# Bidirectional delta-rule recurrence layer, then differential attention layer, with residuals

A Trainium2 kernel in Tile, and a series of changes to it. Each change is traced through the code, then its result is given.

The kernel runs in phases that pass their results through DRAM scratch tensors in `S`: `phase1` projects the tokens in groups, `phase2` runs a chunked recurrence in two directions, `readout` and `project1` join the layers, `attention` works through eight heads of sixteen query tiles, and `finish` applies the last output product. Large products split each operand into a high and a low F32R part and accumulate three matmuls per slice in PSUM. `phase2` and `attention` are software pipelines of Python generators: every loop trip advances several generators by a few steps, and `in_order` keeps each compute engine's instructions in the order in which the code issued them. Tiles come from pools with a fixed number of slots per name, and the scheduler derives semaphores and slot releases from the reads and writes that are traced. In `phase2` the scores run `LEAD = 9` steps ahead of the chain that consumes them, and the triangular inverse for each four steps is issued after the last of their scores.

## The inputs

The reference program's inputs, by name, type and shape:

~~~text
x: float32 [1, 2048, 1024]
c: float32 [1, 1024]
ctx: float32 [1, 256, 1024]
c_ctx: float32 [1024]
ada_w: float32 [2, 1024, 3072]
ada_b: float32 [2, 3072]
norm_g: float32 [2, 1024]
rw_in: float32 [1, 1024, 4352]
rw_mu: float32 [1, 3328]
rw_w0: float32 [1, 2, 1024]
rw_w2: float32 [1, 2, 64, 1024]
rw_a0: float32 [1, 2, 1024]
rw_a2: float32 [1, 2, 64, 1024]
rw_kk: float32 [1, 1024]
rw_ka: float32 [1, 1024]
rw_rk: float32 [1, 16, 64]
rw_gn_g: float32 [1, 1024]
rw_gn_b: float32 [1, 1024]
rw_out: float32 [1, 1024, 1024]
da_in: float32 [1, 1024, 4096]
da_qn: float32 [1, 64]
da_kn: float32 [1, 64]
da_lam: float32 [1, 4, 64]
da_subln: float32 [1, 128]
da_out: float32 [1, 1024, 1024]
~~~

## The kernel

This version passes the check below. Parts that the changes do not touch are left out, as marked.

~~~python
import itertools
import math
from contextlib import ExitStack, contextmanager
import numpy as np
import concourse.bass as bass
import concourse.tile as tile
from concourse import mybir
from concourse.masks import make_identity
F32 = mybir.dt.float32
F32R = mybir.dt.float32r
I32 = mybir.dt.int32
AF = mybir.ActivationFunctionType
ALU = mybir.AluOpType
AX = mybir.AxisListType
PSUM = bass.MemoryType.PSUM
DRAM = bass.MemoryType.DRAM
D = 1024
NCTX = 256
NLAT = 2048
T = NCTX + NLAT
KT = 8
CH = 64
NCH = T // CH
NPAIR = 8
HALF_DECAY = 0.5 * math.exp(-0.5)
LAM_INIT = 0.8 - 0.6 * math.exp(-0.3)
RSQRT_SEED = float(0x5F3759DF)
def bcast(ap, dim, n):
    ap = ap.unsqueeze(dim)
    shape = list(ap.shape)
    shape[dim] = n
    return ap.broadcast_to(shape)
# ... lines 33 to 35 left out
def in_order(k, *engines):
# ... lines 37 to 40 left out
    for ins in k.nc.cur_bb.bb.instructions[start:]:
        if ins.engine in engines:
            if ins.engine in last:
                k.tc.add_manual_dep(
# ... lines 45 to 48 left out
def rsqrt_steps(k, pool, s, n, tag, out=None, spread=None):
    nc = k.nc
    p = s.shape[0]
    y = pool.tile([p, n], F32, name=f"{tag}_y")
    t = pool.tile([p, n], F32, name=f"{tag}_t")
# ... lines 54 to 64 left out
def rsqrt(*args, **kwargs):
    for y in rsqrt_steps(*args, **kwargs):
        pass
    return y
def split_evac(k, dst_h, dst_l, ps):
    k.nc.scalar.copy(dst_h, ps)
    k.nc.vector.tensor_tensor(dst_l, ps, dst_h.bitcast(F32), op=ALU.subtract)
VEC_A = [("ada_b", 0, 24), ("ada_b", 1, 24), ("norm_g", 0, 8), ("norm_g", 1, 8), ("rw_mu", 0, 26),
         ("rw_w0", 0, 16), ("rw_a0", 0, 16)]
VEC_B = [("rw_kk", 0, 8), ("rw_ka", 0, 8), ("rw_rk", 0, 8), ("rw_gn_g", 0, 8), ("rw_gn_b", 0, 8),
         ("c", 0, 8), ("c_ctx", None, 8), ("da_subln", 0, 1)]
def setup(k, st):
    nc, tc, I = k.nc, k.tc, k.I
    con = st.enter_context(tc.tile_pool(name="con", bufs=1))
    k.con = con
    ident = con.tile([128, 128], F32, name="ident")
    make_identity(nc, ident)
    k.ident = ident
    with tc.tile_pool(name="p0", bufs=1) as p0, tc.tile_pool(name="p0w", bufs=3) as p0w, \
            tc.tile_pool(name="p0ps", bufs=2, space=PSUM) as pps:
        vecs = []
        for tag, lst in (("va", VEC_A), ("vb", VEC_B)):
            rows = p0.tile([128, 128], F32, name=f"rows_{tag}")
# ... lines 88 to 97 left out
            ps = pps.tile([128, 512], F32, name="ps")
            nc.tensor.transpose(ps[:, :128], rows, ident)
            v = con.tile([128, 128], F32, name=tag)
# ... lines 101 to 106 left out
        cv = con.tile([128, KT, 2], F32, name="cv")
        k.cv = cv
        th = p0.tile([128, KT], F32, name="th")
# ... lines 110 to 113 left out
    k.mod = [con.tile([128, 24, 2], F32, name=f"mod{layer}") for layer in range(2)]
def modulation(k, layer, lo, hi, width, weights, acc, row, bank):
    nc = k.nc
    spot = lambda c: (slice(32 * (c % 4), 32 * (c % 4) + 2), c // 4)
# ... lines 118 to 140 left out
def gate_rows(k, layer, which, pool, psum, name):
    nc = k.nc
    ones = pool.tile([128, 128], F32, name="ones")
    nc.vector.memset(ones, 1.0)
    out = pool.tile([128, D], F32, name=name)
    for half in range(2):
        ps = psum()
        for j in range(4):
            dg = pool.tile([128, 128], F32, name="dg", bufs=2)
            c = 16 + 4 * half + j
            nc.vector.tensor_scalar(dg, k.ident, k.mod[layer][:, c, which:which + 1], None, op0=ALU.mult)
            nc.tensor.matmul(ps[:, j * 128:(j + 1) * 128], ones, dg, start=(j == 0), stop=True, skip_group_check=True)
        nc.scalar.copy(out[:, 512 * half:512 * half + 512], ps)
    return out
def norm_rows(k, pool, x, junk):
    nc = k.nc
    ss = pool.tile([128, 1], F32, name="nm_ss")
# ... lines 158 to 177 left out
GROUPS = (
# ... lines 179 to 181 left out
)
def src_rows(k, t0, n):
    if t0 < NCTX:
        return k.I["ctx"][0, t0:t0 + n, :]
    return k.I["x"][0, t0 - NCTX:t0 - NCTX + n, :]
def phase1(k):
    nc, tc, I, S = k.nc, k.tc, k.I, k.S
    vec = k.vec
    with ExitStack() as st:
        pool = lambda name, bufs, **kw: st.enter_context(tc.tile_pool(name=name, bufs=bufs, **kw))
# ... lines 192 to 198 left out
        def cvec(name, like):
            return c1.tile([128, like.shape[1]], F32, name=name)
        def derived(name, src, a, b):
            t = cvec(name, src)
            nc.vector.tensor_scalar(t, src, a, b, op0=ALU.mult, op1=ALU.add)
            return t
# ... lines 205 to 214 left out
        bd = c1.tile([128, 128], F32, name="bd")
# ... lines 216 to 218 left out
        bd2 = c1.tile([128, 2], F32, name="bd2")
# ... lines 220 to 222 left out
        smask = c1.tile([128, 13, 64], F32, name="smask")
# ... lines 224 to 227 left out
        for d in range(2):
            e = c1.tile([128, 12, 65], F32, name=f"E1_{d}")
            nc.vector.memset(e[:, :, 0:1] if d == 0 else e[:, :, 64:65], 1.0)
            E1s.append(e)
        bank = lambda pool, name: lambda: pool.tile([128, 512], F32, name=name)
        mmb, msb, uqb = bank(mm, "mmps"), bank(ms, "msps"), bank(uq, "uqps")
        v3 = lambda t: t.rearrange("p (a b) -> p a b", b=64)
        def prepare(i, pool, share):
            x = pool.tile([128, D], F32, name="x")
            nc.sync.dma_start(out=x, in_=src_rows(k, 128 * i, 128))
            h = pool.tile([128, KT, 128], F32, name="ht")
# ... lines 239 to 244 left out
        hH = hp.tile([128, KT, 772], F32R, name="hH")
        hL = hp.tile([128, KT, 772], F32R, name="hL")
        with tc.tile_pool(name="p1a", bufs=3) as wa, tc.tile_pool(name="p1f", bufs=7) as xf:
            first = [prepare(i, xf, 4) for i in range(7)]
            acc = [uqb()]
            for j, _ in enumerate(modulation(k, 0, 0, 4, 4, lambda: wa.tile([128, 2048], F32, name="ada"), acc,
                                             lambda: wa.tile([2, 512], F32, name="modrow"), msb)):
# ... lines 252 to 264 left out
        def load_group(g):
            ew, loads, zeros, segs = GROUPS[g]
            for kt in range(KT):
                raw = (xp.tile([128, D], F32, name="x") if kt % 2 == 0 else
                       xp.tile([128, KT, 128], F32, name="ht").rearrange("p a b -> p (a b)"))
# ... lines 270 to 277 left out
        def weights():
            for col in columns:
                wr = wp.tile([128, KT, 128], F32, name="wr", bufs=1)
                nc.sync.dma_start(out=wr, in_=I["rw_in"][0][:, col:col + 128].rearrange("(a p) c -> p a c", p=128))
                wH = wp.tile([128, KT, 128], F32R, name="wH")
                wL = wp.tile([128, KT, 128], F32R, name="wL")
                split_evac(k, wH, wL, wr)
                ready.append((col, wH, wL))
                return
        def project(col):
            at, wH, wL = ready.pop()
            assert at == col
            weights()
            acc = [mmb() for _ in blocks]
            for kt in range(KT):
                for wt, ht, last in ((wH, hH, False), (wH, hL, False), (wL, hH, True)):
                    for a, (b0, b1) in zip(acc, blocks):
                        nc.tensor.matmul(a[:, :b1 - b0], wt[:, kt, :], ht[:, kt, b0:b1],
                                         start=(kt == 0 and wt is wH and ht is hH), stop=(kt == KT - 1 and last))
            return acc
        def shifted(acc, mi, name, bufs=None):
            U = up.tile([128, 772], F32, name="U")
            for a, (b0, b1) in zip(acc, blocks):
                nc.scalar.copy(U[:, b0:b1], a[:, :b1 - b0])
            m = up.tile([128, 768], F32, name=name, bufs=bufs)
            at = 0
            for c0, _, n in segs:
                sl = slice(at, at + n)
                nc.gpsimd.tensor_tensor(m[:, sl], U[:, c0 - 1:c0 - 1 + n], U[:, c0 + 1:c0 + 1 + n], op=ALU.add)
                nc.scalar.activation(U[:, c0:c0 + n], U[:, c0:c0 + n], AF.Copy, scale=omu[:, mi:mi + 1])
                nc.vector.scalar_tensor_tensor(m[:, sl], m[:, sl], hmu[:, mi:mi + 1], U[:, c0:c0 + n],
                                               op0=ALU.mult, op1=ALU.add)
                at += n
            return m
        def streams(d, g, p, pc, thw, tha, kk, km, rm, uks):
# ... lines 313 to 320 left out
            E2 = up.tile([128, 12, 64], F32, name="E2", bufs=1)
            nc.scalar.activation(E2, c3, AF.Exp, scale=-1.0)
            nc.vector.tensor_copy(k.dec[:, d, 12 * g:12 * g + 12, p], E1[:, :, 64] if d == 0 else E1[:, :, 0])
            QR = up.tile([128, 12, 2, 64], F32, name="QR")
            BK = up.tile([128, 12, 2, 64], F32, name="BK")
            nc.vector.tensor_tensor(QR[:, :, d, :], v3(kk), excl, op=ALU.mult)
            nc.vector.tensor_tensor(QR[:, :, 1 - d, :], v3(rm), incl, op=ALU.mult)
            uk = up.tile([128, 768], F32, name="uk")
# ... lines 329 to 339 left out
        def lora_weights(p):
            cs = slice(p * 128, (p + 1) * 128)
            w2 = wp.tile([128, 4, 128], F32, name="w2r", bufs=1)
            for j, (nm, d) in enumerate((("rw_w2", 0), ("rw_w2", 1), ("rw_a2", 0), ("rw_a2", 1))):
                for half in range(2):
                    nc.sync.dma_start(out=w2[half * 64:half * 64 + 64, j, :], in_=I[nm][0, d, :, cs])
            w2H = wp.tile([128, 4, 128], F32R, name="w2H", bufs=1)
            w2L = wp.tile([128, 4, 128], F32R, name="w2L", bufs=1)
            split_evac(k, w2H, w2L, w2)
            w2s.append((w2H, w2L))
        pending = iter(())
        for g in range(len(GROUPS)):
            ew, _, _, segs = GROUPS[g]
            blocks = ((0, 386), (386, ew))
            gs = slice(768 * g, 768 * g + 768)
            nxt = list(range(6 * g + 7, min(6 * g + 13, T // 128)))
            lora_weights(0)
            if g == 0:
                weights()
            else:
                load_group(g)
            lora = {}
            for j, nm in enumerate(("w", "a")):
                acc = project(4 * D + 128 * j)
                if j == 1:
                    next(pending, None)
                m = shifted(acc, 24 + j, "km" if j == 0 else "rm")
                if nm == "w":
                    nc.scalar.activation(m, m, AF.Tanh)
                for d in range(2):
                    s = sp.tile([128, 768], F32R, name=f"st_{nm}{d}")
                    me, other = (slice(0, 64), slice(64, 128)) if d == 0 else (slice(64, 128), slice(0, 64))
                    nc.scalar.copy(s[me], m[me])
                    nc.vector.tensor_tensor(s[other], m[me], s[me].bitcast(F32), op=ALU.subtract)
                    lora[(nm, d)] = s
            def lora_out(d, j, w2H, w2L, p):
                nm, bias = (("w", hw0), ("a", ha0))[j]
                dst = up.tile([128, 768], F32, name=f"th{nm}", bufs=2)
# ... lines 378 to 386 left out
            for p in range(NPAIR):
# ... lines 388 to 391 left out
                sq = up.tile([128, 768], F32, name="kt", bufs=1)
# ... lines 393 to 404 left out
                ss = up.tile([128, 12], F32, name="ss")
                nc.vector.tensor_scalar(ss, ps[:, :12], 1e-12, None, op0=ALU.add)
                rsb = up.tile([128, 12, 64], F32, name="kt", bufs=1)
# ... lines 408 to 411 left out
                kk = up.tile([128, 768], F32, name="kk", bufs=1)
# ... lines 413 to 424 left out
                sg = up.tile([128, 772], F32, name="sg", bufs=1)
# ... lines 426 to 429 left out
                if p % 2 == 0:
                    vtok = up.tile([128, 6, 2, 2, 64], F32, name="vtok", bufs=1)
# ... lines 432 to 448 left out
                streams(1, g, p, pc, thw[1], tha[1], kk, km, rm, uks)
                def bonus(p, pc, uks, rm, vm, sg, gs, segs):
                    nc.vector.tensor_tensor(uks[0], uks[0], uks[1], op=ALU.add)
                    nc.vector.scalar_tensor_tensor(uks[0], rm, rkv[:, pc], uks[0], op0=ALU.mult, op1=ALU.mult)
                    yield
                    bv = vm
                    for b in range(2):
                        ps = msb()
                        bs = slice(384 * b, 384 * b + 384)
                        nc.tensor.matmul(ps[:, :384], bd, uks[0][:, bs], start=True, stop=True)
                        nc.vector.tensor_tensor(bv[:, bs], ps[:, :384], vm[:, bs], op=ALU.mult)
                    at = 0
                    for c0, t0, n in segs:
                        sl = slice(at, at + n)
                        nc.vector.scalar_tensor_tensor(bv[:, sl], bv[:, sl], hgb[:, pc], sg[:, c0:c0 + n],
                                                       op0=ALU.add, op1=ALU.mult)
                        nc.scalar.activation(sg[:, c0:c0 + n], sg[:, c0:c0 + n], AF.Copy, scale=hgg[:, pc])
                        nc.sync.dma_start(out=S["sgg"][:, p, t0:t0 + n], in_=sg[:, c0:c0 + n])
                        at += n
                    nc.sync.dma_start(out=S["bv"][:, p, gs], in_=bv)
                    yield
# ... lines 470 to 472 left out
ORDER = (list(range(NCH)), list(range(NCTX // CH - 1, -1, -1)) + list(range(NCH - 1, NCTX // CH - 1, -1)))
def causal_masks(k, pool):
    nc = k.nc
    mk = pool.tile([128, 2, 2, 64], F32, name="causal")
    nc.vector.memset(mk, 1.0)
    for d in range(2):
        for slot in range(2):
            strict = slot == d
            for half in range(2):
                v = mk[half * 64:half * 64 + 64, d, slot]
                step = 1 if d == 0 else -1
                nc.gpsimd.affine_select(out=v, in_=v, pattern=[[step, 64]], base=-1 if strict else 0,
                                        channel_multiplier=-step, compare_op=ALU.is_ge, fill=0.0)
    return mk
def phase2(k):
    nc, tc, S = k.nc, k.tc, k.S
    ident = k.ident
    LO, HI = slice(0, 64), slice(64, 128)
    LEAD = 9
    with ExitStack() as st:
        pool = lambda name, bufs, **kw: st.enter_context(tc.tile_pool(name=name, bufs=bufs, **kw))
        c2 = pool("p2c", 1)
        kp = pool("p2k", 2)
        pb = pool("p2pb", LEAD // 2 + 2)
        rp = pool("p2r", 3)
        rs = pool("p2rs", 2)
        ip = pool("p2i", 1)
# ... lines 500 to 502 left out
        Xs = [c2.tile([128, 16, 64], F32, name=f"X{d}") for d in range(2)]
        U = c2.tile([128, 32, 64], F32, name="U")
        Tt = c2.tile([128, 32, 32], F32, name="Tt")
        Dg = c2.tile([128, 32, 32], F32, name="Dg")
        brow = (LO, HI)
        krow = (HI, LO)
        f2 = lambda ap: ap.rearrange("p a b -> p (a b)")
        ji = "p i j -> p j i"
        wide = [128, NPAIR, 2, 64]
        ring = lambda name, n: [c2.tile(wide, F32, name=f"{name}{i}") for i in range(n)]
        LAs, LBs, BAs, BBs = ring("LA", LEAD + 1), ring("LB", LEAD + 1), ring("BA", 2), ring("BB", 2)
        def load(s):
            d, n = s % 2, ORDER[s % 2][s // 2]
            LA, LB = LAs[s % (LEAD + 1)], LBs[s % (LEAD + 1)]
            BA, BB = BAs[s % 2], BBs[s % 2]
            for t, nm, rows in ((BA, "bk", LO), (LA, "qr", LO), (BB, "bk", HI), (LB, "qr", HI)):
                nc.sync.dma_start(out=t[rows], in_=S[nm][d, n, rows])
            return LA, LB, BA, BB
        def scores(d, par, loaded, A32, E, Pb):
            LA, LB, BA, BB = loaded
            yield LA, LB, Pb
            br, kr = brow[d], krow[d]
            for ab in range(2):
                L, B = ((LA, BA), (LB, BB))[ab]
                for q in range(2):
                    ps = sc.tile([128, 4, 2, 64], F32, name="scps")
# ... lines 529 to 535 left out
                    for blk in range(2):
                        r = slice(br.start + 32 * blk, br.start + 32 * blk + 32)
                        nc.scalar.copy(A32[r, :, c0:c0 + 4].rearrange("p t c -> p c t"),
                                       ps[r, :, d, 32 * blk:32 * blk + 32])
                    e, ec = (slice(0, 32), slice(32, 64)) if d == 0 else (slice(96, 128), slice(0, 32))
                    nc.scalar.copy(E[e, c0:c0 + 4, :], ps[e, :, d, ec])
                    nc.vector.tensor_tensor(L[krow[ab], prs], ps[kr], bcast(mk[kr, d], 1, 4), op=ALU.mult)
                    nc.vector.tensor_tensor(Pb[br, h0:h0 + 4], ps[br, :, 1 - d], bcast(mk[br, d, 1 - d], 1, 4),
                                            op=ALU.mult)
                    yield
        def invert(A32):
            N = ip.tile([128, 32, 32], F32, name="N", bufs=2)
            nc.vector.transpose(N[LO], A32[LO])
            nc.vector.transpose(N[HI].rearrange(ji), A32[HI])
            nc.gpsimd.affine_select(out=N, in_=N, pattern=[[1, 32], [-1, 32]], base=-1, channel_multiplier=0,
                                    compare_op=ALU.is_ge, fill=0.0)
            for m in range(1, 31):
                t = ip.tile([128, 31 - m, m], F32, name="rank1")
                nc.gpsimd.tensor_tensor(t, bcast(N[:, m + 1:32, m], 2, m), bcast(N[:, m, 0:m], 1, 31 - m), op=ALU.mult)
                nc.gpsimd.tensor_tensor(N[:, m + 1:32, 0:m], N[:, m + 1:32, 0:m], t, op=ALU.subtract)
            nc.gpsimd.memset(N.rearrange("p i j -> p (i j)")[:, 0:1024:33], -1.0)
            return N
        def unpack(N):
            lanes = lambda g: slice(32 * g, 32 * g + 32)
            nc.vector.transpose(Tt[lanes(0)].rearrange(ji), N[lanes(0)].rearrange(ji))
            yield
            nc.vector.transpose(Tt[lanes(3)].rearrange(ji), N[lanes(3)])
            yield
            nc.vector.transpose(Dg[LO].rearrange(ji), N[LO])
            yield
            nc.vector.transpose(Dg[HI].rearrange(ji), N[HI].rearrange(ji))
            yield
        parts = ((slice(0, 32), slice(32, 64), slice(32, 64)), (slice(96, 128), slice(64, 96), slice(0, 32)))
        def join_rows(E, par):
            cs = slice(16 * par, 16 * par + 16)
            ps = ch.tile([128, 16, 32], F32, name="chps")
            for h in range(16):
                c = 16 * par + h
                for e, m, uc in parts:
                    nc.tensor.matmul(ps[m, h], E[e, c], Tt[e, c], start=(h == 0), stop=True, skip_group_check=True)
            for e, m, uc in parts:
                nc.scalar.copy(Tt[m, cs], ps[m])
        def join(par):
            cs = slice(16 * par, 16 * par + 16)
            for g in range(4):
                r = slice(32 * g, 32 * g + 32)
                nc.vector.tensor_scalar(U[r, cs, 32 * (g % 2):32 * (g % 2) + 32], Dg[r, cs], -1.0, None,
                                        op0=ALU.mult)
            yield
            ps = ch.tile([128, 16, 32], F32, name="chps")
            for h in range(16):
                c = 16 * par + h
                for e, m, uc in parts:
                    nc.tensor.matmul(ps[e, h], Tt[m, c], U[m, c, uc], start=(h == 0), stop=True, skip_group_check=True)
            for e, m, uc in parts:
                nc.scalar.copy(U[e, cs, uc], ps[e])
            yield
        def load_keys(q):
            d, n = q % 2, ORDER[q % 2][q // 2]
            t = kp.tile(wide, F32, name="BK")
            nc.sync.dma_start(out=t, in_=S["bk"][d, n])
            return t
        def new_rx(i, d):
            RX = rp.tile([128, 16, 64], F32, name="RX")
            n = ORDER[d][i]
            rows = S["v"][64 * n:64 * n + 64].rearrange("t (h v) -> t h v", v=64)
            nc.sync.dma_start(out=RX[HI, 0:8], in_=rows[:, 0:8])
            nc.sync.dma_start(out=RX[LO, 8:16], in_=rows[:, 8:16])
            return RX
        def turned(BK, KB):
            for q in range(2):
                ps = sc.tile([128, 4, 128], F32, name="scps")
# ... lines 608 to 611 left out
        def chain(i, d, par, prep, KB):
# ... lines 613 to 617 left out
            RS = rs.tile([128, 16, 64], F32, name="RS")
# ... lines 619 to 623 left out
            for ab in range(2):
                ps = xo.tile([128, 8, 64], F32, name="xops")
                px.append(ps)
                L = (LA, LB)[ab]
# ... lines 628 to 633 left out
            pa = ch.tile([128, 8, 64], F32, name="chps")
# ... lines 635 to 642 left out
            pS = ch.tile([128, 8, 64], F32, name="chps")
# ... lines 644 to 652 left out
            for ab in range(2):
                rows = brow[ab]
                hs = slice(8 * ab, 8 * ab + 8)
                if not last:
                    nc.vector.tensor_tensor(RXi[rows, hs], pS[rows], RXi[rows, hs], op=ALU.add)
                    nc.vector.tensor_tensor(RXn[rows, hs], RXi[rows, hs], bcast(k.dec[rows, d, n], 2, 64), op=ALU.mult)
                nc.scalar.copy(RS[kr, hs], px[ab][kr])
            nc.sync.dma_start(out=S["o"][d, 64 * n:64 * n + 64].rearrange("t (h v) -> t h v", v=64), in_=RS[kr])
            yield
        nq = 2 * getattr(k, "nchunk", NCH)
        prep, tiles, loaded, keys = {}, {}, {}, {}
        none = iter(())
        step = lambda g: next(g, None)
        loaded[0] = load(0)
        for i in range(2):
            for t in BAs[i], LAs[i]:
                nc.vector.memset(t[HI], 0.0)
            for t in BBs[i], LBs[i]:
                nc.gpsimd.memset(t[LO], 0.0)
            if i == 0:
                mk = causal_masks(k, c2)
        RX = []
        for d in range(2):
            RX.append(new_rx(0, d))
            nc.vector.memset(RX[d][LO, 0:8], 0.0)
            nc.vector.memset(RX[d][HI, 8:16], 0.0)
        for i in range(2, LEAD + 1):
            nc.gpsimd.memset(LAs[i][HI], 0.0)
            nc.gpsimd.memset(LBs[i][LO], 0.0)
        nc.vector.memset(U[32:64, :, 0:32], 0.0)
        nc.vector.memset(U[64:96, :, 32:64], 0.0)
        for d in range(2):
            nc.vector.memset(Xs[d][krow[d]], 0.0)
        late = None
        turn = itertools.cycle((("BK", kp), ("RS", rs)))
        def spare():
            name, pool = next(turn)
            return pool.tile([128, D], F32, name=name)
        def modulations(parts, space, pool, name):
            bank = lambda: pool.tile([128, 512], F32, name=name)
            for layer, lo, hi in parts:
                yield from modulation(k, layer, lo, hi, 2, space, {lo // 4: bank()}, lambda: space()[0:2, :512], bank)
# ... lines 695 to 700 left out
        with in_order(k, mybir.EngineType.PE, mybir.EngineType.DVE, mybir.EngineType.Activation, mybir.EngineType.Pool):
            for q in range(-LEAD, nq):
# ... lines 703 to 706 left out
                if q >= 0:
                    KB = kp.tile(wide, F32, name="KB")
                    b = turned(keys.pop(q), KB)
                    c = chain(q // 2, q % 2, q // 2 % 2, prep.pop(q), KB)
                step(c)
                more = q >= -2 and q - q % 4 + 4 < nq
                if more and q % 4 == 3:
                    for par in range(2):
                        join_rows(tiles[q // 4 + 1][1], par)
                    j, late = join(0), join(1)
                if more and q % 4 == 2:
                    u = unp = unpack(tiles[q // 4 + 1][2])
                if more and q % 4 == 3:
                    u = unp
                if q >= 0 and q % 4 == 0:
                    j = late
                if s < nq:
                    if s % 4 == 0:
                        tiles[s // 4] = [ip.tile([128, 32, 32], F32, name="A32", bufs=1),
                                         ip.tile([128, 32, 32], F32, name="E", bufs=2), None]
                    A32, E, _ = tiles[s // 4]
                    if s % 2 == 0:
                        Pb = pb.tile([128, 16, 64], F32, name="Pb")
                    g = scores(s % 2, s // 2 % 2, loaded.pop(s), A32, E, Pb)
                    prep[s] = step(g)
                for who in (u, j, b, g, u, b, c, g, g, j, u, c, g):
                    step(who)
                for _ in range(5 if -5 <= q < 0 else 2 if s >= nq else 0):
                    step(mods[q > 0])
                if s + 1 < nq:
                    loaded[s + 1] = load(s + 1)
                if s < nq and s % 4 == 3:
                    tiles[s // 4][2] = invert(A32)
def split_weights(k, raw_pool, dst_h, dst_l, src, kts=4):
    n = src.shape[1]
    for k0 in range(0, KT, kts):
        raw = raw_pool.tile([128, kts, n], F32, name="wraw")
        k.nc.sync.dma_start(out=raw, in_=src[k0 * 128:(k0 + kts) * 128].rearrange("(a p) c -> p a c", p=128))
        split_evac(k, dst_h[:, k0:k0 + kts], dst_l[:, k0:k0 + kts], raw)
def matmul_split(k, ps, sH, sL, mH, mL, kts=KT):
    for kt in range(kts):
        for s, m, last in ((sH, mH, False), (sH, mL, False), (sL, mH, True)):
            k.nc.tensor.matmul(ps, s(kt), m(kt), start=(kt == 0 and s is sH and m is mH),
                               stop=(kt == kts - 1 and last))
def readout(k):
    nc, tc, S = k.nc, k.tc, k.S
    with ExitStack() as st:
        pool = lambda name, bufs, **kw: st.enter_context(tc.tile_pool(name=name, bufs=bufs, **kw))
# ... lines 755 to 760 left out
        mmb = lambda: mm.tile([128, 512], F32, name="mmps")
        tpb = lambda: tp.tile([128, 512], F32, name="tps")
        flat = lambda t: t.rearrange("p a b -> p (a b)")
        ab = lambda t: t.rearrange("p (a b) v -> p a b v", a=2)
        wH = wp.tile([128, KT, D], F32R, name="woH")
        wL = wp.tile([128, KT, D], F32R, name="woL")
        def rows(i, first):
            ts = slice(128 * i, 128 * i + 128)
            of = xp.tile([128, 16, 64], F32, name="of")
            ob = xp.tile([128, 16, 64], F32, name="ob")
            sgg = xp.tile([128, NPAIR, 128], F32, name="sgg")
            bv = xp.tile([128, NPAIR, 128], F32, name="bv")
            nc.sync.dma_start(out=flat(of), in_=S["o"][0, ts])
            nc.sync.dma_start(out=flat(ob), in_=S["o"][1, ts])
            (nc.vector if first else nc.gpsimd).tensor_tensor(of, of, ob, op=ALU.add)
            if first:
                fetch(0)
            nc.sync.dma_start(out=sgg, in_=S["sgg"][:, :, ts])
            nc.sync.dma_start(out=bv, in_=S["bv"][:, :, ts])
            mean = sp.tile([128, 16], F32, name="mean")
            nc.vector.tensor_reduce(mean, of, axis=AX.X, op=ALU.add)
            nc.vector.tensor_scalar(mean, mean, 1.0 / 64, None, op0=ALU.mult)
            nc.vector.tensor_tensor(of, of, bcast(mean, 2, 64), op=ALU.subtract)
            nc.scalar.activation(ob, of, AF.Square)
            var = sp.tile([128, 16], F32, name="var")
            nc.vector.tensor_reduce(var, ob, axis=AX.X, op=ALU.add)
            nc.vector.tensor_scalar(var, var, 1.0 / 64, 64e-5, op0=ALU.mult, op1=ALU.add)
            rstd = rsqrt(k, sp, var, 16, "gn")
            yn = flat(ob).rearrange("p (b c) -> p b c", c=128)
            nc.vector.tensor_tensor(yn.rearrange("p b (a v) -> p a b v", a=2), ab(of), ab(bcast(rstd, 2, 64)),
                                    op=ALU.mult)
            yield
            for half in range(2):
                hs = slice(4 * half, 4 * half + 4)
                ps = tpb()
                for j in range(4):
                    nc.tensor.transpose(ps[:, 128 * j:128 * j + 128], yn[:, 4 * half + j], k.ident)
                nc.vector.tensor_tensor(sgg[:, hs], ps.rearrange("p (a b) -> p a b", b=128), sgg[:, hs], op=ALU.mult)
            nc.gpsimd.tensor_tensor(sgg, sgg, bv, op=ALU.add)
            yH = xp.tile([128, NPAIR, 128], F32R, name="yH")
            yL = xp.tile([128, NPAIR, 128], F32R, name="yL")
            split_evac(k, yH, yL, sgg)
            yield yH, yL
        def product(i, yH, yL):
            which = 1 if 128 * i < NCTX else 0
            x = xp.tile([128, D], F32, name="x", bufs=3)
            nc.sync.dma_start(out=x, in_=src_rows(k, 128 * i, 128))
            for half in range(2):
# ... lines 809 to 812 left out
                t = sp.tile([128, 512], F32, name="gated")
# ... lines 814 to 817 left out
            h = xp.tile([128, KT, 128], F32, name="ht")
# ... lines 819 to 823 left out
        N = T // 128
# ... lines 825 to 827 left out
        def fetch(q):
            raws[q] = [k.raw.tile([128, 4, 256], F32, name="wraw") for _ in range(2)]
# ... lines 830 to 832 left out
        def split(q):
            for j, raw in enumerate(raws.pop(q)):
                at = slice(4 * j, 4 * j + 4), slice(256 * q, 256 * q + 256)
                split_evac(k, wH[:, *at], wL[:, *at], raw)
# ... lines 837 to 860 left out
def in_weights(k, pool, n):
    wH = pool.tile([128, KT, 256], F32R, name="wH")
    wL = pool.tile([128, KT, 256], F32R, name="wL")
# ... lines 864 to 866 left out
def in_rows(k, t0):
    raw = k.raw.tile([128, KT, 128], F32, name="hraw")
    k.nc.sync.dma_start(out=raw, in_=k.S["ht"][:, :, t0:t0 + 128])
    return raw
GRP = 1152
GT = GRP // 128
def rope_tables():
    rows = np.repeat(np.arange(NLAT // 64), 64).astype(np.float32)
    cols = np.tile(np.arange(64), NLAT // 64).astype(np.float32)
# ... lines 876 to 882 left out
def project1(k):
    nc, tc, I, S = k.nc, k.tc, k.I, k.S
    with ExitStack() as st:
        pool = lambda name, bufs, **kw: st.enter_context(tc.tile_pool(name=name, bufs=bufs, **kw))
# ... lines 887 to 893 left out
        for j, nm in enumerate(("da_qn", "da_kn")):
            g = cp.tile([128, 64], F32, name=nm)
# ... lines 896 to 899 left out
        sub = cp.tile([128, 128], F32, name="subln")
        nc.sync.dma_start(out=sub, in_=I["da_subln"].broadcast_to([128, 128]))
        nc.vector.tensor_scalar(sub, sub, 0.5 * (1.0 - LAM_INIT), None, op0=ALU.mult)
        hH = hp.tile([128, KT, GRP], F32R, name="hH")
        hL = hp.tile([128, KT, GRP], F32R, name="hL")
        ready, count = k.ahead, itertools.count(len(k.ahead))
        def weights():
            n = next(count)
            if n < 16 * T // GRP:
                ready.append(in_weights(k, wp if n // 2 % 2 else k.early, n))
        def store(c, t0, out):
            kind = "qqkkvvgg"[c]
            r0 = t0 - NCTX if kind in "qg" else t0
            nc.sync.dma_start(out=S[{"q": "q", "k": "k", "v": "v1", "g": "sg1"}[kind]]
                              [r0:r0 + 128, 512 * (c % 2):512 * (c % 2) + 512], in_=out)
        def normed(c, g, tab, pair):
            n = len(pair)
            sqs = []
            ss = ep.tile([128, 2, 8], F32, name="ss", bufs=2)
            for j, (i, ps) in enumerate(pair):
                sq = ep.tile([128, 8, 64], F32, name="sq")
# ... lines 921 to 928 left out
            for j, (i, ps) in enumerate(pair):
                y = ep.tile([128, 512], F32, name="out")
# ... lines 931 to 941 left out
        def rotation(g):
            rope = rp.tile([128, 2, GT, 64], F32, name="rope")
# ... lines 944 to 946 left out
            tab = [rp.tile([128, 2, GT, 64], F32, name=f"tab{j}") for j in range(2)]
# ... lines 948 to 951 left out
        for g in range(T // GRP):
            for c in range(8):
# ... lines 954 to 957 left out
                for at, i in enumerate((*range(skip, GT), *range(skip))):
# ... lines 959 to 969 left out
                    ps = mm.tile([128, 512], F32, name="mmps")
# ... lines 971 to 979 left out
                    out = ep.tile([128, 512], F32, name="out")
# ... lines 981 to 990 left out
KTL = T // 128
QTL = NLAT // 128
BANKS = tuple((b, min(b + 512, T)) for b in range(0, T, 512))
CUT = (0, 768, 1536, T)
def attention(k):
    nc, tc, I, S = k.nc, k.tc, k.I, k.S
    with ExitStack() as st:
        pool = lambda name, bufs, **kw: st.enter_context(tc.tile_pool(name=name, bufs=bufs, **kw))
# ... lines 999 to 1009 left out
        lv = cp.tile([128, 4, 64], F32, name="lv")
        nc.sync.dma_start(out=lv.rearrange("p a b -> p (a b)"),
                          in_=I["da_lam"].rearrange("o a b -> o (a b)").broadcast_to([128, 256]))
        ls = cp.tile([128, 2], F32, name="ls")
# ... lines 1014 to 1016 left out
        neglam = cp.tile([128, 1], F32, name="neglam")
        nc.vector.scalar_tensor_tensor(neglam, ls[:, 1:2], -LAM_INIT, ls[:, 0:1], op0=ALU.add, op1=ALU.subtract)
        one = cp.tile([128, 1], F32, name="one")
        nc.vector.memset(one, 1.0)
        heads = {}
        def load_head(h):
            hs = slice(128 * h, 128 * h + 128)
            H = heads[h] = Ctx()
            tile3 = lambda ap: ap[:, hs].rearrange("(j p) e -> p j e", p=128)
            H.kraw = rp.tile([128, KTL, 128], F32, name="kraw", bufs=1)
            nc.sync.dma_start(out=H.kraw, in_=tile3(S["k"]))
            H.q = rp.tile([128, QTL, 128], F32, name="qraw")
            nc.sync.dma_start(out=H.q, in_=tile3(S["q"]))
            H.v = kp.tile([128, KTL, 128], F32, name="v")
            nc.sync.dma_start(out=H.v, in_=tile3(S["v1"]))
            H.sg = rp.tile([128, QTL, 128], F32, name="sg")
            nc.sync.dma_start(out=H.sg, in_=tile3(S["sg1"]))
            H.ks = [kp.tile([128, T], F32R, name=f"ks{c}") for c in range(2)]
            H.o = op.tile([128, QTL, 128], F32, name="o")
            H.ss = op.tile([128, QTL], F32, name="ss")
            H.z0 = op.tile([128, QTL], F32, name="z0")
        def doubled(src, name, bufs):
            t = sp.tile([128, src.shape[1], 2, 64], F32, name=name, bufs=bufs)
            nc.gpsimd.tensor_tensor(t, bcast(src, 2, 2), one.unsqueeze(2).unsqueeze(3).broadcast_to(list(t.shape)), op=ALU.mult)
            return t
        def flip(ps, t):
            for j in range(t.shape[1]):
                nc.tensor.transpose(ps[:, 128 * j:128 * j + 128], t[:, j].rearrange("p a b -> p (a b)"), k.ident)
        def keys(h):
            H = heads[h]
            for c in range(2):
                for b0, b1 in BANKS:
                    k2 = doubled(H.kraw[:, b0 // 128:b1 // 128, 64 * c:64 * c + 64], "k2", 2)
                    yield
                    ps = tp.tile([128, 512], F32, name="tps")
# ... lines 1052 to 1058 left out
        def query(n):
# ... lines 1060 to 1062 left out
            ps = tp.tile([128, 512], F32, name="tps")
            flip(ps, q2)
            yield
            qt = qp.tile([128, 256], F32, name="qt")
            qh = qp.tile([128, 256], F32R, name="qh")
            ql = qp.tile([128, 256], F32R, name="ql")
# ... lines 1069 to 1074 left out
        def scores(n, c, between):
# ... lines 1076 to 1078 left out
            mx = sp.tile([128, 5], F32, name=f"mx{c}")
            ps = []
            for b, (b0, b1) in enumerate(BANKS):
                s = sc.tile([128, 512], F32, name=f"sc{b}")
# ... lines 1083 to 1089 left out
            m = sp.tile([128, 1], F32, name=f"m{c}")
            nc.vector.tensor_reduce(m, mx, axis=AX.X, op=ALU.max, negate=True)
            return ps, m
        def exponentials(n, c, ps, m):
            if c == 0:
                tiles[n] = [pp.tile([128, T], F32, name="p0", bufs=3), pp.tile([128, T], F32, name="p1")]
            z = sp.tile([128, 5], F32, name=f"z{c}")
# ... lines 1097 to 1100 left out
        def combine(n, z0, z1):
            h, t = divmod(n, QTL)
            zs = heads[h].z0[:, t:t + 1]
            r = sp.tile([128, 1], F32, name="r")
# ... lines 1105 to 1113 left out
        def values(n):
            h, t = divmod(n, QTL)
            H = heads[h]
            P0 = tiles.pop(n)[0]
            acc = pv.tile([128, 128], F32, name="pv")
            at = {}
            def transpose(b, eng):
                b0, b1 = BANKS[b]
                ps = tp.tile([128, 512], F32, name="tps")
                for c in range(b0, b1, 128):
                    nc.tensor.transpose(ps[:, c - b0:c - b0 + 128], P0[:, c:c + 128], k.ident)
                at[b] = ap.tile([128, 512], F32, name="at", bufs=4)
                (eng.copy if eng is nc.scalar else eng.tensor_copy)(at[b][:, :b1 - b0], ps[:, :b1 - b0])
# ... lines 1127 to 1131 left out
            def close():
                nc.vector.tensor_copy(H.o[:, t], acc)
            def square():
                sq = sp.tile([128, 128], F32, name="sq", bufs=1)
                nc.scalar.activation(sq, H.o[:, t], AF.Square, accum_out=H.ss[:, t:t + 1])
            return transpose, product, close, square
        def readout1(h, t0, t1):
            H = heads[h]
            ts = slice(t0, t1)
            n = t1 - t0
            rz = sp.tile([128, n], F32, name=f"rz{n}")
            nc.vector.reciprocal(rz, H.z0[:, ts])
            ss = sp.tile([128, n], F32, name=f"rss{n}")
            nc.vector.tensor_tensor(ss, H.ss[:, ts], rz, op=ALU.mult)
            nc.vector.tensor_tensor(ss, ss, rz, op=ALU.mult)
            nc.vector.tensor_scalar(ss, ss, 1.0 / 128, 1e-5, op0=ALU.mult, op1=ALU.add)
            yield
            for y in rsqrt_steps(k, sp, ss, n, f"sub{n}"):
                yield
            nc.vector.tensor_tensor(y, y, rz, op=ALU.mult)
            for c in range(t0, t1, 4 if t0 == 0 else 2):
                cs = slice(c, c + (4 if t0 == 0 else 2))
                eng = nc.gpsimd if c % 4 == 0 else nc.vector
                eng.tensor_tensor(H.o[:, cs], H.o[:, cs], H.sg[:, cs], op=ALU.mult)
                eng.tensor_tensor(H.o[:, cs], H.o[:, cs], bcast(y[:, cs.start - t0:cs.stop - t0], 2, 128), op=ALU.mult)
                yield
            nc.sync.dma_start(out=S["y"][128 * t0:128 * t1, 128 * h:128 * h + 128].rearrange("(j p) e -> p j e", p=128),
                              in_=H.o[:, ts])
        nh = getattr(k, "nheads", 8)
        N = nh * QTL
        load_head(0)
        for _ in keys(0):
            pass
        qs = [query(n) for n in range(N)]
        for _ in qs[0]:
            pass
        for _ in qs[1]:
            pass
        ends = {QTL * h + QTL - 1: (0, QTL) for h in range(nh - 1)}
        ends.update({N - 5: (0, QTL - 4), N - 1: (QTL - 4, QTL)})
        zs = {}
        none = iter(())
        kgen, rgen, square = none, none, None
        skip = lambda *a: None
        with in_order(k, mybir.EngineType.PE, mybir.EngineType.DVE, mybir.EngineType.Activation, mybir.EngineType.Pool):
            for n in range(N + 2):
                h, t = divmod(n, QTL)
                if t == 2 and h + 1 < nh:
                    load_head(h + 1)
# ... lines 1181 to 1211 left out
                if n + 2 < N:
                    next(qs[n + 2])
                if n < N:
                    zs[n] = z0, exponentials(n, 1, *s1)
                if n + 2 < N:
                    next(qs[n + 2])
                close()
                next(joint, None)
                if t >= 4:
                    next(kgen, None)
                for _ in range(2 if n > N - 4 else 1):
                    next(rgen, None)
                if n - 2 in ends:
                    square()
                    square = None
                    for _ in rgen:
                        pass
                    rgen = readout1((n - 2) // QTL, *ends[n - 2])
            for _ in rgen:
                pass
def finish(k):
    nc, tc, S = k.nc, k.tc, k.S
    with ExitStack() as st:
        pool = lambda name, bufs, **kw: st.enter_context(tc.tile_pool(name=name, bufs=bufs, **kw))
        wp = pool("p6w", 1)
        wr = pool("p6r", 2)
        mp = pool("p6m", 1)
        xp = pool("p6x", 5)
        sp = pool("p6s", 2)
        mm = pool("p6mm", 4, space=PSUM)
        tp = pool("p6t", 3, space=PSUM)
        wH = wp.tile([128, KT, D], F32R, name="woH")
        wL = wp.tile([128, KT, D], F32R, name="woL")
        def rows(i):
            ts = slice(128 * i, 128 * i + 128)
            y = xp.tile([128, D], F32, name="y")
            x = xp.tile([128, D], F32, name="x")
            nc.sync.dma_start(out=y, in_=S["y"][ts])
            nc.sync.dma_start(out=x, in_=S["x1"][ts])
            yH = xp.tile([128, KT, 128], F32R, name="yH")
            yL = xp.tile([128, KT, 128], F32R, name="yL")
            for half in range(2):
                hs = slice(4 * half, 4 * half + 4)
                ps = tp.tile([128, 4, 128], F32, name="tps")
                for j in range(4):
                    kt = 4 * half + j
                    nc.tensor.transpose(ps[:, j], y[:, kt * 128:(kt + 1) * 128], k.ident)
                split_evac(k, yH[:, hs], yL[:, hs], ps)
            return x, yH, yL
        def products(group, n, before):
            for half in range(2):
                cs = slice(512 * half, 512 * half + 512)
                acc = [mm.tile([128, 512], F32, name="mmps") for _ in group]
                w = D // n
                for c in range(0, 512, w):
                    before((512 * half + c) // w)
                    qs = slice(512 * half + c, 512 * half + c + w)
                    for ps, (i, (x, yH, yL)) in zip(acc, group):
                        matmul_split(k, ps[:, c:c + w], lambda kt: yH[:, kt], lambda kt: yL[:, kt],
                                     lambda kt: wH[:, kt, qs], lambda kt: wL[:, kt, qs])
                for ps, (i, (x, yH, yL)) in zip(acc, group):
                    t = sp.tile([128, 512], F32, name="gated")
                    nc.vector.tensor_tensor(t, ps, gate[:, cs], op=ALU.mult)
                    nc.vector.tensor_tensor(x[:, cs], x[:, cs], t, op=ALU.add)
            for i, (x, yH, yL) in group:
                nc.sync.dma_start(out=k.out[128 * i:128 * i + 128], in_=x)
        def weights(q):
            cs = slice(256 * q, 256 * q + 256)
            split_weights(k, wr, wH[:, :, cs], wL[:, :, cs], k.I["da_out"][0][:, cs])
        weights(0)
        first = [(i, rows(i)) for i in range(4)]
        gate = gate_rows(k, 1, 0, mp, lambda: mm.tile([128, 512], F32, name="mmps"), "gate")
        products(first, 4, lambda q: weights(q) if q else None)
        for i in range(4, QTL):
            products([(i, rows(i))], 2, lambda q: None)
SCRATCH = {
    "ht": [128, KT, T],
    "qr": [2, NCH, 128, NPAIR, 2, 64],
    "bk": [2, NCH, 128, NPAIR, 2, 64],
    "bv": [128, NPAIR, T],
    "sgg": [128, NPAIR, T],
    "v": [T, D],
    "o": [2, T, D],
# ... lines 1295 to 1301 left out
def block(tc, ins, out):
    with ExitStack() as st:
        k = Ctx()
        k.nc, k.tc, k.I, k.out = tc.nc, tc, ins, out
        dram = st.enter_context(tc.tile_pool(name="scratch", bufs=1, space=DRAM))
        k.S = {name: dram.tile(shape, F32, name=f"s_{name}") for name, shape in SCRATCH.items()}
        setup(k, st)
        k.dec = k.con.tile([128, 2, NCH, NPAIR], F32, name="dec")
        phase1(k)
        phase2(k)
        with tc.tile_pool(name="early", bufs=2) as k.early, tc.tile_pool(name="raw", bufs=2) as k.raw:
# ... lines 1313 to 1317 left out
NAMES = ["x", "c", "ctx", "c_ctx", "ada_w", "ada_b", "norm_g", "rw_in", "rw_mu", "rw_w0", "rw_w2", "rw_a0", "rw_a2",
         "rw_kk", "rw_ka", "rw_rk", "rw_gn_g", "rw_gn_b", "rw_out", "da_in", "da_qn", "da_kn", "da_lam", "da_subln",
         "da_out"]
def kernel(**inputs):
# ... lines 1322 to 1326 left out
    ins = {name: nc.dram_tensor(f"in_{name}_dram", arrays[f"in_{name}_dram"].shape, F32, kind="ExternalInput").ap()
           for name in NAMES + ["rope"]}
    out = nc.dram_tensor("out_0_dram", (1, NLAT, D), F32, kind="ExternalOutput").ap()
# ... lines 1330 to 1334 left out
~~~

## The check

Each version is built for the chip and then run in the instruction-level simulator with its race detector on. The run must end, and the outputs must be finite and agree with the reference within bounds. A version can fail by a data race (a PSUM bank conflict among them), a semaphore race, a deadlock, NaN or inf, wrong values, a read of memory that it has not written, or a refusal by the build. The simulator fills memory that was never written with NaN and refuses most reads of bytes that still belong to an earlier tile. Tile gives a tile its slot at its first write; tiles of one tag take their slots in the order in which the code first writes them, while other ready work may be reordered; a deadlock over slots is found when the kernel is built.

## Change 1, to the kernel above

~~~diff
--- before.py
+++ after.py
@@ -1168,7 +1168,7 @@
         for _ in qs[1]:
             pass
         ends = {QTL * h + QTL - 1: (0, QTL) for h in range(nh - 1)}
-        ends.update({N - 5: (0, QTL - 4), N - 1: (QTL - 4, QTL)})
+        ends.update({N - 9: (0, QTL - 8), N - 5: (QTL - 8, QTL - 4), N - 1: (QTL - 4, QTL)})
         zs = {}
         none = iter(())
         kgen, rgen, square = none, none, None
@@ -1219,7 +1219,7 @@
                 next(joint, None)
                 if t >= 4:
                     next(kgen, None)
-                for _ in range(2 if n > N - 4 else 1):
+                for _ in range(2 if n > N - 9 else 1):
                     next(rgen, None)
                 if n - 2 in ends:
                     square()
@@ -1236,13 +1236,17 @@
         wp = pool("p6w", 1)
         wr = pool("p6r", 2)
         mp = pool("p6m", 1)
-        xp = pool("p6x", 5)
+        xp = pool("p6x", 3)
         sp = pool("p6s", 2)
         mm = pool("p6mm", 4, space=PSUM)
         tp = pool("p6t", 3, space=PSUM)
         wH = wp.tile([128, KT, D], F32R, name="woH")
         wL = wp.tile([128, KT, D], F32R, name="woL")
-        def rows(i):
+        for q in range(4):
+            cs = slice(256 * q, 256 * q + 256)
+            split_weights(k, wr, wH[:, :, cs], wL[:, :, cs], k.I["da_out"][0][:, cs])
+        gate = gate_rows(k, 1, 0, mp, lambda: mm.tile([128, 512], F32, name="mmps"), "gate")
+        for i in range(QTL):
             ts = slice(128 * i, 128 * i + 128)
             y = xp.tile([128, D], F32, name="y")
             x = xp.tile([128, D], F32, name="x")
@@ -1257,33 +1261,15 @@
                     kt = 4 * half + j
                     nc.tensor.transpose(ps[:, j], y[:, kt * 128:(kt + 1) * 128], k.ident)
                 split_evac(k, yH[:, hs], yL[:, hs], ps)
-            return x, yH, yL
-        def products(group, n, before):
             for half in range(2):
                 cs = slice(512 * half, 512 * half + 512)
-                acc = [mm.tile([128, 512], F32, name="mmps") for _ in group]
-                w = D // n
-                for c in range(0, 512, w):
-                    before((512 * half + c) // w)
-                    qs = slice(512 * half + c, 512 * half + c + w)
-                    for ps, (i, (x, yH, yL)) in zip(acc, group):
-                        matmul_split(k, ps[:, c:c + w], lambda kt: yH[:, kt], lambda kt: yL[:, kt],
-                                     lambda kt: wH[:, kt, qs], lambda kt: wL[:, kt, qs])
-                for ps, (i, (x, yH, yL)) in zip(acc, group):
-                    t = sp.tile([128, 512], F32, name="gated")
-                    nc.vector.tensor_tensor(t, ps, gate[:, cs], op=ALU.mult)
-                    nc.vector.tensor_tensor(x[:, cs], x[:, cs], t, op=ALU.add)
-            for i, (x, yH, yL) in group:
-                nc.sync.dma_start(out=k.out[128 * i:128 * i + 128], in_=x)
-        def weights(q):
-            cs = slice(256 * q, 256 * q + 256)
-            split_weights(k, wr, wH[:, :, cs], wL[:, :, cs], k.I["da_out"][0][:, cs])
-        weights(0)
-        first = [(i, rows(i)) for i in range(4)]
-        gate = gate_rows(k, 1, 0, mp, lambda: mm.tile([128, 512], F32, name="mmps"), "gate")
-        products(first, 4, lambda q: weights(q) if q else None)
-        for i in range(4, QTL):
-            products([(i, rows(i))], 2, lambda q: None)
+                ps = mm.tile([128, 512], F32, name="mmps")
+                matmul_split(k, ps, lambda kt: yH[:, kt], lambda kt: yL[:, kt],
+                             lambda kt: wH[:, kt, cs], lambda kt: wL[:, kt, cs])
+                t = sp.tile([128, 512], F32, name="gated")
+                nc.vector.tensor_tensor(t, ps, gate[:, cs], op=ALU.mult)
+                nc.vector.tensor_tensor(x[:, cs], x[:, cs], t, op=ALU.add)
+            nc.sync.dma_start(out=k.out[ts], in_=x)
 SCRATCH = {
     "ht": [128, KT, T],
     "qr": [2, NCH, 128, NPAIR, 2, 64],
~~~

The change splits the last head's `readout1` into three column ranges instead of two, and rewrites `finish` as one loop over row tiles with weights loaded first and `p6x` at three slots. Two things are to be checked: whether `H.o`, `H.ss` and `H.z0` are complete over each range when its `readout1` reads them, and whether three slots suffice for `y`, `x`, `yH` and `yL`.

With `nh` = 8, N is 128 and the last head's keys are 119, 123 and 127, so t = 7, 11 and 15, for columns 0:8, 8:12 and 12:16. Each range ends at its key's own column. `readout1` is made at n = key + 2, after `close()` has issued the write of `H.o[:, t]` and `square()` that of `H.ss[:, t]`. The unchanged key N - 1 reads `H.z0` through column 15 at that same distance. The column loop visits 0, 4, then 8, 10, then 12, 14. `for _ in rgen:` ends each range before the next is bound, and the loop after the trips ends the third, so rows 0:1024, 1024:1536 and 1536:2048 are all stored.

In `finish` every reader of `y`, `x`, `yH` and `yL` stands in the trip that made them. Trip i + 3 therefore waits only for accesses of trip i, all earlier in the code, and three slots close no circle. Four `mmps` and three `tps` tiles take seven of the eight PSUM banks. The stores `k.out[ts]` cover 16 * 128 = 2048 rows.

Verdict: it passes the check.

Result: the version passed the check.

## Change 2, on top of change 1

~~~diff
--- before.py
+++ after.py
@@ -1219,13 +1219,10 @@
                 next(joint, None)
                 if t >= 4:
                     next(kgen, None)
-                for _ in range(2 if n > N - 9 else 1):
-                    next(rgen, None)
+                next(rgen, None)
                 if n - 2 in ends:
                     square()
                     square = None
-                    for _ in rgen:
-                        pass
                     rgen = readout1((n - 2) // QTL, *ends[n - 2])
             for _ in rgen:
                 pass
~~~

The change advances `rgen` once per iteration and no longer runs it to its end before rebinding it to the next `readout1`. Two things are to be checked: whether a head's `H.sg` and `H.o` keep their slots until its `readout1` last accesses them, and whether each `readout1` generator reaches its store into `S["y"]` before `rgen` is rebound.

`load_head` is called at `t == 2` with `h + 1 < nh`, so its last call is at n = 98, for head 7. A slot is released only after every traced access to its tile, and a generator that is dropped traces fewer accesses. Through n = 119 the version it starts from also takes one step per trip. `H.sg` and `H.o` keep their slots as long as they are read.

The range (0, 8) of head 7 has key 119, so its `readout1` is bound at n = 121, and key 123 rebinds `rgen` at n = 125. `next(rgen, None)` stands above the rebinding, so the generator gets four calls, at n = 122 to 125. It needs one for the first `yield`, one or more inside `rsqrt_steps`, since `y` is bound there, two for c = 0 and c = 4, and one more to reach the store. Five or more exceed four. The range (8, 12) fails in the same way, with the calls at n = 126 to 129. Head 6, bound at n = 113 and replaced at n = 121, gets eight calls for six plus the yields of `rsqrt_steps`, and loses its store as well if those are three or more.

Rows 0:1536 of columns 896:1024 of `S["y"]` are thus never written. `finish` loads `S["y"][ts]` at full width and takes in the NaN from i = 0 on.

Verdict: it produces NaN or inf.

Result: the version produced NaN or inf.

~~~text
NonfiniteError: s_y_69 has 32768 nan elements, 25%
~~~

## Change 3, to the kernel above

~~~diff
--- before.py
+++ after.py
@@ -347,6 +347,28 @@
             w2L = wp.tile([128, 4, 128], F32R, name="w2L", bufs=1)
             split_evac(k, w2H, w2L, w2)
             w2s.append((w2H, w2L))
+        gates, vtok = [None, None], None
+        def bonus(p, pc, uks, rm, vm, gs, segs, out):
+            nc.vector.tensor_tensor(uks[0], uks[0], uks[1], op=ALU.add)
+            nc.vector.scalar_tensor_tensor(uks[0], rm, rkv[:, pc], uks[0], op0=ALU.mult, op1=ALU.mult)
+            yield
+            bv = vm
+            for b in range(2):
+                ps = msb()
+                bs = slice(384 * b, 384 * b + 384)
+                nc.tensor.matmul(ps[:, :384], bd, uks[0][:, bs], start=True, stop=True)
+                nc.vector.tensor_tensor(bv[:, bs], ps[:, :384], vm[:, bs], op=ALU.mult)
+            yield
+            sg = gates[p % 2]
+            at = 0
+            for c0, t0, n in segs:
+                sl = slice(at, at + n)
+                nc.vector.scalar_tensor_tensor(bv[:, sl], bv[:, sl], hgb[:, pc], sg[:, c0:c0 + n],
+                                               op0=ALU.add, op1=ALU.mult)
+                nc.scalar.activation(sg[:, c0:c0 + n], sg[:, c0:c0 + n], AF.Copy, scale=hgg[:, pc])
+                out.dma_start(out=S["sgg"][:, p, t0:t0 + n], in_=sg[:, c0:c0 + n])
+                at += n
+            out.dma_start(out=S["bv"][:, p, gs], in_=bv)
         pending = iter(())
         for g in range(len(GROUPS)):
             ew, _, _, segs = GROUPS[g]
@@ -362,7 +384,8 @@
             for j, nm in enumerate(("w", "a")):
                 acc = project(4 * D + 128 * j)
                 if j == 1:
-                    next(pending, None)
+                    for _ in pending:
+                        pass
                 m = shifted(acc, 24 + j, "km" if j == 0 else "rm")
                 if nm == "w":
                     nc.scalar.activation(m, m, AF.Tanh)
~~~

The change adds a `bonus` with a new signature, `gates` and `vtok` ahead of the group loop, keeps the `bonus` inside the pair loop, and drains `pending` at `j == 1`. Two things are to be checked: whether the `bonus` bound when `pending` is made matches its call's arguments, and whether the drained steps finish with `rm` and `uks` before `shifted` writes the next `rm` tile.

`def bonus(p, pc, uks, rm, vm, sg, gs, segs):` still stands in the pair loop and binds the same local name of `phase1` as the added `def`. In the kernel above, a call ahead of the first run of that inner `def` would have met an unbound name, so every call comes after it. From then on the name means the inner function, whose parameters the diff leaves alone. The added function is never entered, and `vtok` is assigned again at p = 0, which is even.

At g = 0 `pending` is `iter(())` and the drain does nothing. For g > 0 it is a generator of the previous group's pairs. Its reads of `rm` and `uks[1]` stand before its first `yield`, its matmuls on `uks[0]` before its second, and nothing follows that. The loop `for _ in pending:` stands above `shifted(acc, 24 + j, ...)`, so all these accesses precede the first write of the next `rm` tile in the code, and a slot is released only after every traced access to its tile.

`segs`, `gs` and `sg` are arguments, so the new group's bindings do not reach the generator. Each `msb()` bank is consumed by the next `tensor_tensor`, so the drain holds none.

Verdict: it passes the check.

Result: the version passed the check.

## Change 4, to the kernel above

~~~diff
--- before.py
+++ after.py
@@ -491,26 +491,30 @@
     LEAD = 9
     with ExitStack() as st:
         pool = lambda name, bufs, **kw: st.enter_context(tc.tile_pool(name=name, bufs=bufs, **kw))
+        cx = pool("p2x", 1)
+        ca = pool("p2a", 1)
+        ip = pool("p2i", 1)
+        pb = pool("p2pb", LEAD // 2 + 2)
         c2 = pool("p2c", 1)
         kp = pool("p2k", 2)
-        pb = pool("p2pb", LEAD // 2 + 2)
         rp = pool("p2r", 3)
         rs = pool("p2rs", 2)
-        ip = pool("p2i", 1)
         sc = pool("p2sc", 3, space=PSUM)
         xo = pool("p2xo", 2, space=PSUM)
         ch = pool("p2ch", 3, space=PSUM)
-        Xs = [c2.tile([128, 16, 64], F32, name=f"X{d}") for d in range(2)]
-        U = c2.tile([128, 32, 64], F32, name="U")
-        Tt = c2.tile([128, 32, 32], F32, name="Tt")
-        Dg = c2.tile([128, 32, 32], F32, name="Dg")
+        Xs = [cx.tile([128, 16, 64], F32, name=f"X{d}") for d in range(2)]
+        Tt = cx.tile([128, 32, 32], F32, name="Tt")
         brow = (LO, HI)
         krow = (HI, LO)
         f2 = lambda ap: ap.rearrange("p a b -> p (a b)")
         ji = "p i j -> p j i"
         wide = [128, NPAIR, 2, 64]
-        ring = lambda name, n: [c2.tile(wide, F32, name=f"{name}{i}") for i in range(n)]
-        LAs, LBs, BAs, BBs = ring("LA", LEAD + 1), ring("LB", LEAD + 1), ring("BA", 2), ring("BB", 2)
+        ring = lambda pool, name, n0, n: [pool.tile(wide, F32, name=f"{name}{i}") for i in range(n0, n)]
+        BAs, BBs, LAs, LBs = (ring(ca, name, 0, n) for name, n in (("BA", 2), ("BB", 2), ("LA", 3), ("LB", 3)))
+        LAs += ring(c2, "LA", 3, LEAD + 1)
+        LBs += ring(c2, "LB", 3, LEAD + 1)
+        U = c2.tile([128, 32, 64], F32, name="U")
+        Dg = c2.tile([128, 32, 32], F32, name="Dg")
         def load(s):
             d, n = s % 2, ORDER[s % 2][s // 2]
             LA, LB = LAs[s % (LEAD + 1)], LBs[s % (LEAD + 1)]
@@ -543,18 +547,20 @@
                     nc.vector.tensor_tensor(Pb[br, h0:h0 + 4], ps[br, :, 1 - d], bcast(mk[br, d, 1 - d], 1, 4),
                                             op=ALU.mult)
                     yield
-        def invert(A32):
+        def invert(A32, eng):
             N = ip.tile([128, 32, 32], F32, name="N", bufs=2)
             nc.vector.transpose(N[LO], A32[LO])
             nc.vector.transpose(N[HI].rearrange(ji), A32[HI])
             nc.gpsimd.affine_select(out=N, in_=N, pattern=[[1, 32], [-1, 32]], base=-1, channel_multiplier=0,
                                     compare_op=ALU.is_ge, fill=0.0)
+            yield N
             for m in range(1, 31):
                 t = ip.tile([128, 31 - m, m], F32, name="rank1")
-                nc.gpsimd.tensor_tensor(t, bcast(N[:, m + 1:32, m], 2, m), bcast(N[:, m, 0:m], 1, 31 - m), op=ALU.mult)
-                nc.gpsimd.tensor_tensor(N[:, m + 1:32, 0:m], N[:, m + 1:32, 0:m], t, op=ALU.subtract)
+                eng.tensor_tensor(t, bcast(N[:, m + 1:32, m], 2, m), bcast(N[:, m, 0:m], 1, 31 - m), op=ALU.mult)
+                eng.tensor_tensor(N[:, m + 1:32, 0:m], N[:, m + 1:32, 0:m], t, op=ALU.subtract)
+                if m % 2 == 0:
+                    yield
             nc.gpsimd.memset(N.rearrange("p i j -> p (i j)")[:, 0:1024:33], -1.0)
-            return N
         def unpack(N):
             lanes = lambda g: slice(32 * g, 32 * g + 32)
             nc.vector.transpose(Tt[lanes(0)].rearrange(ji), N[lanes(0)].rearrange(ji))
@@ -661,28 +667,24 @@
             yield
         nq = 2 * getattr(k, "nchunk", NCH)
         prep, tiles, loaded, keys = {}, {}, {}, {}
-        none = iter(())
+        none = inv = iter(())
         step = lambda g: next(g, None)
-        loaded[0] = load(0)
-        for i in range(2):
-            for t in BAs[i], LAs[i]:
-                nc.vector.memset(t[HI], 0.0)
-            for t in BBs[i], LBs[i]:
-                nc.gpsimd.memset(t[LO], 0.0)
+        loaded[0], loaded[1] = load(0), load(1)
+        for i in range(LEAD + 1):
+            for t, rows in ((BAs, HI), (LAs, HI), (BBs, LO), (LBs, LO)):
+                if i < len(t):
+                    nc.gpsimd.memset(t[i][rows], 0.0)
             if i == 0:
-                mk = causal_masks(k, c2)
+                mk = causal_masks(k, ca)
         RX = []
         for d in range(2):
             RX.append(new_rx(0, d))
-            nc.vector.memset(RX[d][LO, 0:8], 0.0)
-            nc.vector.memset(RX[d][HI, 8:16], 0.0)
-        for i in range(2, LEAD + 1):
-            nc.gpsimd.memset(LAs[i][HI], 0.0)
-            nc.gpsimd.memset(LBs[i][LO], 0.0)
-        nc.vector.memset(U[32:64, :, 0:32], 0.0)
-        nc.vector.memset(U[64:96, :, 32:64], 0.0)
+            nc.gpsimd.memset(RX[d][LO, 0:8], 0.0)
+            nc.gpsimd.memset(RX[d][HI, 8:16], 0.0)
+        nc.gpsimd.memset(U[32:64, :, 0:32], 0.0)
+        nc.gpsimd.memset(U[64:96, :, 32:64], 0.0)
         for d in range(2):
-            nc.vector.memset(Xs[d][krow[d]], 0.0)
+            nc.gpsimd.memset(Xs[d][krow[d]], 0.0)
         late = None
         turn = itertools.cycle((("BK", kp), ("RS", rs)))
         def spare():
@@ -731,12 +733,23 @@
                     prep[s] = step(g)
                 for who in (u, j, b, g, u, b, c, g, g, j, u, c, g):
                     step(who)
-                for _ in range(5 if -5 <= q < 0 else 2 if s >= nq else 0):
+                    if who is g:
+                        step(inv)
+                        if -5 <= q < 0:
+                            step(mods[0])
+                if q == -2:
+                    for who in (inv, inv, unp, unp, unp):
+                        step(who)
+                for _ in range(1 if -5 <= q < 0 else 2 if s >= nq else 0):
                     step(mods[q > 0])
-                if s + 1 < nq:
+                if 1 <= s < nq - 1:
                     loaded[s + 1] = load(s + 1)
                 if s < nq and s % 4 == 3:
-                    tiles[s // 4][2] = invert(A32)
+                    inv = invert(A32, nc.vector if s < 4 else nc.gpsimd)
+                    tiles[s // 4][2] = step(inv)
+                    if s >= 4:
+                        for _ in inv:
+                            pass
 def split_weights(k, raw_pool, dst_h, dst_l, src, kts=4):
     n = src.shape[1]
     for k0 in range(0, KT, kts):
~~~

The change regroups the pools of `phase2`, moves memsets to `nc.gpsimd`, preloads `loaded[1]`, and makes `invert` a generator whose first run is spread over iterations on `nc.vector`. Two things are to be checked: whether each scores operand in `LAs`, `LBs`, `BAs` and `BBs` is loaded and zeroed before its first read, and whether `unpack` transposes `N` only after `invert` has finished it.

`load(0)` and `load(1)` fill entries 0 and 1, and the loop over `range(LEAD + 1)` zeroes the other halves of two `BAs`, two `BBs`, ten `LAs` and ten `LBs` ahead of the main loop. `1 <= s < nq - 1` then loads from s = 2 on, one trip before `loaded.pop(s)`. The first place holds.

`s` leads `q` by 9. At q = -6 `step(inv)` returns `N` with its diagonal filled with 0 by `affine_select`. Sixteen steps remain: fifteen for m = 1 to 30 in twos, and one for the `memset` to -1.0. `g` stands four times in the tuple, so q = -5, -4 and -3 reach m = 24.

At q = -2 `u = unp` heads the tuple, so `Tt[lanes(0)]` is transposed from `N` with m = 25 to 30 undone. Lane 3 follows after m = 26, and `Dg[LO]` after m = 30 but ahead of the `memset`. The tracked accesses to `N` keep this order. The block under `if q == -2` has only `Dg[HI]` left. `join` copies 0 in place of 1 onto the diagonal of `U` in rows 0:64, and the chain carries the wrong inverse into the output.

Verdict: it gives wrong values.

Result: the version gave wrong values.

~~~text
output 0 (1, 2048, 1024): relative error 7.413e-02 (under 2e-2 is asked for); farthest at (0, 907, 886): 309.85101318359375 for -134.74815368652344
~~~
